# A change to a kernel

A Trainium2 kernel in raw Bass. Each change is traced through the code before it is run; then its result is given, and at the end why.

## The inputs

From the reference program:

~~~python
D_MODEL = 1024
BATCH = 1
SEQ = 2048
DEPTH = 1
D_MIX = D_MODEL
D_MLSTM = D_MIX // 2
N_MLSTM_HEADS = 4
MLSTM_HEAD_DIM = D_MLSTM // N_MLSTM_HEADS
D_CONV = D_MIX - D_MLSTM
CONV_WIDTH = 3
CHUNK = 64
FORGET_BIAS_LO = 3.0
FORGET_BIAS_HI = 6.0
N_GROUPS = 4
EXPERTS_PER_GROUP = 8
N_EXPERTS = N_GROUPS * EXPERTS_PER_GROUP
TOP_K = 2
D_FF_EXPERT = D_MODEL // 2
MOE_BLOCK = 128
RMS_EPS = 1e-6
F_OFF = 4 * D_MLSTM + N_MLSTM_HEADS
D_PROJ = 4 * D_MLSTM + 2 * N_MLSTM_HEADS + 3 * D_CONV
SPLIT_POINTS = (
    D_MLSTM,
    2 * D_MLSTM,
    3 * D_MLSTM,
    4 * D_MLSTM,
    4 * D_MLSTM + N_MLSTM_HEADS,
    4 * D_MLSTM + 2 * N_MLSTM_HEADS,
    4 * D_MLSTM + 2 * N_MLSTM_HEADS + D_CONV,
    4 * D_MLSTM + 2 * N_MLSTM_HEADS + 2 * D_CONV,
)
kernel_name = "hymba_mlstm_shortconv_hmoe_block"
_drawn_inputs = setup_inputs
def setup_inputs(seed: int = 0) -> dict:
    key = jax.random.key(seed)
    ks = jax.random.split(key, 16)
    nrm = jax.random.normal
    x = nrm(ks[0], (BATCH, SEQ, D_MODEL), jnp.float32)
    norm_mix = 1.0 + 0.02 * nrm(ks[1], (DEPTH, D_MODEL), jnp.float32)
    w_in = nrm(ks[2], (DEPTH, D_MODEL, D_PROJ), jnp.float32) * (D_MODEL ** -0.5)
    b_in = 0.01 * nrm(ks[3], (DEPTH, D_PROJ), jnp.float32)
    b_in = b_in.at[:, F_OFF:F_OFF + N_MLSTM_HEADS].add(
        jnp.linspace(FORGET_BIAS_LO, FORGET_BIAS_HI, N_MLSTM_HEADS, dtype=jnp.float32))
    conv_w = nrm(ks[4], (DEPTH, CONV_WIDTH, D_CONV), jnp.float32) * (CONV_WIDTH ** -0.5)
    w_out = nrm(ks[5], (DEPTH, D_MIX, D_MODEL), jnp.float32) * (D_MIX ** -0.5)
    norm_ffn = 1.0 + 0.02 * nrm(ks[6], (DEPTH, D_MODEL), jnp.float32)
    w_group = nrm(ks[7], (DEPTH, D_MODEL, N_GROUPS), jnp.float32) * (D_MODEL ** -0.5)
    b_group = 0.01 * nrm(ks[8], (DEPTH, N_GROUPS), jnp.float32)
    w_expert = nrm(ks[9], (DEPTH, D_MODEL, N_EXPERTS), jnp.float32) * (D_MODEL ** -0.5)
    b_expert = 0.01 * nrm(ks[10], (DEPTH, N_EXPERTS), jnp.float32)
    w_gate = nrm(ks[11], (DEPTH, N_EXPERTS, D_MODEL, D_FF_EXPERT), jnp.float32) * (D_MODEL ** -0.5)
    w_up = nrm(ks[12], (DEPTH, N_EXPERTS, D_MODEL, D_FF_EXPERT), jnp.float32) * (D_MODEL ** -0.5)
    w_down = nrm(ks[13], (DEPTH, N_EXPERTS, D_FF_EXPERT, D_MODEL), jnp.float32) * (D_FF_EXPERT ** -0.5)
    norm_final = 1.0 + 0.02 * nrm(ks[14], (D_MODEL,), jnp.float32)
    return {
        'x': x, 'norm_mix': norm_mix, 'w_in': w_in, 'b_in': b_in, 'conv_w': conv_w,
        'w_out': w_out, 'norm_ffn': norm_ffn, 'w_group': w_group, 'b_group': b_group,
        'w_expert': w_expert, 'b_expert': b_expert, 'w_gate': w_gate, 'w_up': w_up,
        'w_down': w_down, 'norm_final': norm_final,
    }
def setup_inputs(seed=0):
    import zlib
    import numpy as np
    out = dict(_drawn_inputs(seed))
    spreads = {}
    factors = {'b_group': 6.146, 'b_expert': 4.629, 'norm_final': 8.26, 'norm_ffn': 2.729}
    for name, (base, spread) in spreads.items():
        noise = np.random.default_rng([zlib.crc32(name.encode()), seed]).standard_normal(out[name].shape)
        drawn = base * np.exp(spread * noise) if base else spread * noise
        out[name] = jnp.asarray(drawn.astype(out[name].dtype))
    for name, factor in factors.items():
        out[name] = (out[name] * factor).astype(out[name].dtype)
    return out
~~~

## The kernel

This version passes the check below. Parts that the changes do not touch are left out, as marked.

~~~python
import math
from contextlib import ExitStack
import concourse.bass as bass
from concourse import mybir
P = 128
F32 = mybir.dt.float32
I32 = mybir.dt.int32
ALU = mybir.AluOpType
ACT = mybir.ActivationFunctionType
AX = mybir.AxisListType
H = 4
CW = 3
NG, EG = 4, 8
CAP = 160
EPS = 1e-6
NEG = -1e30
def build(nc, x, xT_d, w_slots, channel_d, bias_d, w_out, w_router, late_d, gfin_d, w_gu, w_dn, out):
    _, S, D = x.shape
    NE, FF = w_gu.shape[0], w_dn.shape[1] * 256
    DM = D // 2
    DH = DM // H
    KT = D // P
    NTILE = S // P
    CT = 4
    TB = CT * P
    NB = S // TB
    MT = DM // P
    FT = FF // P
    GATES = 4 * DM
    CONV = GATES + 2 * H
    WC = 256
# ... lines 32 to 39 stand in the diff
    TC = D // TQ
    NR = NG + NE
# ... lines 42 to 46 left out
    x2_d = nc.dram_tensor("x2_rows", (S + CAP, D), F32, kind="Internal").ap()
# ... lines 48 to 50 left out
    with ExitStack() as ctx:
        sems = {}
        def S_(name):
            if name not in sems:
                sems[name] = ctx.enter_context(nc.semaphore(name))
            return sems[name]
        def sb(name, shape, dt=F32):
            return ctx.enter_context(nc.sbuf_tensor(name, shape, dt))
        PROJ = ctx.enter_context(nc.psum_tensor("ps_proj", [P, 2, 512], F32))
        SC = ctx.enter_context(nc.psum_tensor("ps_scores", [P, 512], F32))
        RB = ctx.enter_context(nc.psum_tensor("ps_rows", [P, 512], F32))
        NUM = ctx.enter_context(nc.psum_tensor("ps_num", [P, 2, 512], F32))
# ... lines 63 to 77 left out
        wo = sb("wo", [P, KT, D])
# ... lines 79 to 81 left out
        ones = sb("ones", [P, P])
# ... lines 83 to 101 left out
        yT = sb("yT", [P, KT, TB])
# ... lines 103 to 123 left out
        assert D == 2 * FF and FT == 4
# ... lines 125 to 130 stand in the diff
        slot_no = sb("slot_no", [P, SLOTS])
        JT = 2 * CT
        tokp = sb("tokp", [P, NB + 1, JT])
        rank = sb("rank", [P, NB + 1, JT])
        expert = sb("expert", [P, NB + 1, JT])
        weight = sb("weight", [P, NB + 1, JT])
        before = sb("before", [P, CT + 1, NE])
        tab = sb("tab", [2 * NE, CAP])
        tab4 = sb("tab4", [2 * NE, P])
        pad = sb("pad", [P, 2])
        jcol = sb("jcol", [P, 1])
        idx = sb("idx", [P, NE + 1], I32)
        idx4 = sb("idx4", [P, NE + 1], I32)
        wgt = sb("wgt", [P, NE + 1])
        wgt4 = sb("wgt4", [P, NE + 1])
        total = sb("total", [P, NE])
        item_e = sb("item_e", [P, OVMAX], I32)
        n_over = sb("n_over", [P, 1], I32)
        over_i = sb("over_i", [P, NB * JT], I32)
        over_v = sb("over_v", [P, NB * JT, 2])
# ... lines 151 to 158 left out
        TL = CT // 2
# ... lines 160 to 163 left out
        xT = hnT[:].rearrange("p k t -> p (k t)")[:, 0:KT * CAP].rearrange("p (k t) -> p k t", k=KT)
        sgt = qT[:].rearrange("p k t -> p (k t)")[:, 0:FT * CAP].rearrange("p (k t) -> p k t", k=FT)
        hT = kT[:].rearrange("p k t -> p (k t)")[:, 0:FT * CAP].rearrange("p (k t) -> p k t", k=FT)
# ... lines 167 to 172 stand in the diff
        squares, squares4 = xres[0][:], xres[1][:, 0:TC]
# ... lines 174 to 182 left out
        SPLIT = ["q", "q", "k", "k", "cc", "cx", "cb", "cc", "cx", "cb"]
# ... lines 184 to 260 left out
        VQ = KH * WC
# ... lines 262 to 274 left out
        def v_loaded(b, i):
            if i == 1:
                return S_("w_loaded0"), (b * (SLOTS_B // 2) + 4) * 16
            if i == 6:
# ... lines 279 to 285 stand in the diff
            per = WG if n == OG else WC
# ... lines 287 to 294 left out
        def own_instruction(eng):
            eng.sem_inc(S_("waits_done"), 1)
        block = ctx.enter_context(nc.Block())
        @block.sync
        def _(sp):
# ... lines 300 to 385 left out
            def expert_weights(e, first, k):
                for j in range(NWS):
                    if not first:
                        sp.wait_ge(S_("wgu_used"), (k - 1) * NWS + j + 1)
# ... lines 390 to 397 stand in the diff
            expert_weights(0, True, 0)
            sp.dma_start(gfin, gfin_d.partition_broadcast(P)).then_inc(S_("gfin_loaded"), 16)
# ... lines 400 to 407 stand in the diff
                with sp.If(g * OVS < n):
                    with sp.Fori(0, OVS) as j:
# ... lines 410 to 412 left out
        def _(pe):
# ... lines 414 to 676 left out
            GU = [PROJ[:, 0, :], PROJ[:, 1, :], SC[:], RB[:]]
# ... lines 678 to 715 stand in the diff
                        if half == 0 and f % 2 == 0:
                            pe.wait_ge(S_(f"wd_loaded{f // 2}"), (k + 1) * 16)
# ... lines 718 to 723 stand in the diff
                                       start=(f == 0), stop=(f == FT - 1), tile_position=(0, j * R1))
                    if f % 2 == 1:
# ... lines 726 to 737 stand in the diff
                with pe.If(g * OVS < n):
                    with pe.Fori(0, OVS) as j:
# ... lines 740 to 744 left out
        def _(act):
# ... lines 746 to 846 left out
                store_rows(3)
# ... lines 848 to 861 stand in the diff
                    else:
# ... lines 863 to 885 stand in the diff
                with act.If(g * OVS < n):
                    with act.Fori(0, OVS) as j:
# ... lines 888 to 892 left out
        def _(pool):
            pool.sem_inc(S_("rs2_ready"), 1)
# ... lines 895 to 908 left out
            pool.affine_select(out=ident[:], in_=ident[:], compare_op=ALU.not_equal, fill=1.0, base=0,
                               pattern=[[-1, P]], channel_multiplier=1).then_inc(m, 1)
            pool.affine_select(out=cneg[:], in_=cneg[:], compare_op=ALU.is_ge, fill=NEG, base=0,
                               pattern=[[1, P]], channel_multiplier=-1).then_inc(m, 1)
            pool.affine_select(out=upper[:], in_=upper[:], compare_op=ALU.is_gt, fill=0.0, base=0,
                               pattern=[[1, P]], channel_multiplier=-1).then_inc(m, 1)
            pool.affine_select(out=sel[:], in_=sel[:], compare_op=ALU.not_equal, fill=1.0, base=0,
                               pattern=[[-1, H], [0, P]], channel_multiplier=1).then_inc(m, 1)
            pool.memset(cmask[:].rearrange("h (c t) -> h c t", c=CT)[:, :, 0:1], 0.0).then_inc(m, 1)
# ... lines 918 to 924 stand in the diff
                pool.iota(slot_no[:, P + j * R1:P + (j + 1) * R1], pattern=[[1, R1]], base=P, channel_multiplier=0,
                          allow_small_or_imprecise_dtypes=True).then_inc(rc, 1)
            for j in range(2):
                pool.iota(tokp[:, :, j * CT:(j + 1) * CT], pattern=[[TB, NB + 1], [P, CT]], base=1 - TB,
# ... lines 929 to 944 stand in the diff
                own_instruction(pool)
# ... lines 946 to 1061 left out
            pool.wait_ge(S_("over_cleared"), 16)
            for i in range(2):
# ... lines 1064 to 1073 stand in the diff
                                        bass.IndirectOffsetOnAxis(ap=idx4[:, col:col + 1], axis=0)
# ... lines 1075 to 1085 stand in the diff
            def rows_out(k, col):
                def inverse_rms(j):
# ... lines 1088 to 1115 stand in the diff
                                        ).then_inc(S_("out4_written"), 16)
            def over_slot(k):
                if k > 0:
                    pool.wait_ge(S_("over_stored"), 16 * k)
                    own_instruction(pool)
                pool.indirect_dma_start(over_d, bass.IndirectOffsetOnAxis(ap=over_i[:, k:k + 1], axis=0),
                                        over_v[:, k, :], None
                                        ).then_inc(S_("over_stored"), 16)
# ... lines 1124 to 1138 stand in the diff
                with pool.If(g * OVS < n):
                    with pool.Fori(0, OVS) as j:
# ... lines 1141 to 1149 stand in the diff
                            pool.dma_start(over_l[q * R1:(q + 1) * R1, 1, :], over_d[bass.ds(o * CAP + P, R1)]
                                           ).then_inc(S_("over_loaded"), 16)
                        pool.wait_ge(S_("over_loaded"), 16 * (TQ + 1) * (o + 1))
                        own_instruction(pool)
                        st = S_("over_step")
                        pool.tensor_copy(idx[:, NE:NE + 1], over_l[:, 0, 0:1]).then_inc(st, 1)
                        pool.wait_ge(st, 6 * o + 1)
                        own_instruction(pool)
                        pool.tensor_copy(wgt[:, NE:NE + 1], over_l[:, 0, 1:2]).then_inc(st, 1)
# ... lines 1159 to 1166 left out
                        pool.tensor_tensor(over_l[:, 1, 0:1], over_l[:, 1, 0:1], jcol[:], ALU.add).then_inc(st, 1)
                        pool.wait_ge(st, 6 * o + 5)
                        own_instruction(pool)
                        pool.tensor_copy(idx4[:, NE:NE + 1], over_l[:, 1, 0:1]).then_inc(st, 1)
                        pool.wait_ge(st, 6 * o + 6)
                        own_instruction(pool)
                        gather(k, NE, k)
# ... lines 1174 to 1186 stand in the diff
                dve.wait_ge(S_("rs_ready"), b + 1)
                for t in range(CT):
                    i_ = dve.tensor_scalar(rdiag[:, t, :], ident[:], ssx[:, 2, t:t + 1], None, ALU.mult)
                i_.then_inc(S_("rdiag_ready"), 1)
# ... lines 1191 to 1233 left out
            class Route:
# ... lines 1235 to 1255 left out
                def then(self, ins):
                    self.n += 1
                    ins.then_inc(rt, 1)
                    dve.wait_ge(rt, (self.r + self.t0 // TL) * NSTEP + self.n)
# ... lines 1260 to 1314 left out
                def experts(self, then):
                    e_ = eidx[:].unsqueeze(1).unsqueeze(1).broadcast_to([P, 2, self.T, NE])
                    then(dve.tensor_tensor(self.pr, self.mk, e_, ALU.mult))
                    then(dve.tensor_reduce(self.kept(expert).unsqueeze(3), self.pr, AX.X, ALU.add))
# ... lines 1319 to 1324 left out
                def one_hot(self):
# ... lines 1326 to 1333 left out
                    dve.sem_inc(S_("hot_ready"), 1)
            def route_added(r):
                dve.wait_ge(S_("table_done"), r)
                dve.tensor_tensor(tab[:], tab[:], RB[0:2 * NE, 0:CAP], ALU.add).then_inc(S_("table_added"), 1)
            dve.sem_inc(rt, NSTEP)
            dve.wait_ge(S_("route_consts"), NRC)
            dve.scalar_tensor_tensor(out=pad[:, 1:2], in0=jcol[:], scalar=-float(R1), in1=pad[:, 0:1], op0=ALU.mult,
                                     op1=ALU.add).then_inc(S_("pad_step"), 1)
# ... lines 1342 to 1347 stand in the diff
                    return PROJ[:, n % 2, :]
                E = S_("bank_emptied")
                def sums(r):
# ... lines 1351 to 1787 left out
            def then(ins):
                at[0] += 1
                ins.then_inc(it, 1)
# ... lines 1791 to 1853 stand in the diff
                for half, y in enumerate((STA[:, 1, :], NUM[:, 0, :])):
                    if half == 1:
# ... lines 1856 to 1896 stand in the diff
                    with dve.Fori(0, OVS) as j:
                        i = g * OVS + j + NE
# ... lines 1899 to 1902 left out
    P = 128
# ... lines 1904 to 1920 left out
    gate, up, down = (i[name][0] for name in ("w_gate", "w_up", "w_down"))
# ... lines 1922 to 1948 left out
~~~

## The check

Each version is built for the chip and then run in the instruction-level simulator with its race detector on. The run must end, and the outputs must be finite and agree with the reference within bounds. A version can fail by a data race, a semaphore race, a deadlock, NaN or inf, wrong values, a read of memory that it has not written, or a refusal by the build. The simulator fills memory that was never written with NaN and refuses most reads of bytes that still belong to an earlier tile.

## Change 1, to the kernel above

~~~diff
--- before.py
+++ after.py
@@ -32,8 +32,9 @@
     WG = WC + 2 * H
     SLOTS_B = 14
     E1 = DH + 1
-    OVMAX = (2 * S) // CAP
-    OVS = 5
+    R2 = 16
+    NLARGE, NSMALL = 8, 12
+    OVMAX, OVS = 30, 5
     OVG = OVMAX // OVS
     R1 = CAP - P
     TQ = P // R1
@@ -125,6 +126,10 @@
         zero_f = sb("zero_f", [80, P])
         order = sb("order", [P, EG])
         eidx = sb("eidx", [P, NE])
+        kept_first = sb("kept_first", [P, NE])
+        mtail = sb("mtail", [P, 2])
+        expert_of = sb("expert_of", [P, NE], I32)
+        cap_of = sb("cap_of", [P, NE])
         ksteps = sb("ksteps", [P, 2 * EG])
         item_n = sb("item_n", [P, OVMAX])
         SLOTS = P + TQ * R1
@@ -167,6 +172,22 @@
         yr = xin[0]
         yr4 = xin[1][:, 0:TC]
         routing = ww[0][:]
+        ROUND_ = "LSMSMLSM"
+        kinds = ROUND_ * (NE // len(ROUND_))
+        columns = {"L": P + R1, "M": P + R2, "S": P}
+        first_rank = {"L": 0, "M": NLARGE, "S": NE - NSMALL}
+        assert kinds.count("L") == NLARGE and kinds.count("S") == NSMALL and kinds[0] == "L"
+        rank_of = [first_rank[kinds[k]] + kinds[:k].count(kinds[k]) for k in range(NE)]
+        def no_tail(k):
+            return kinds[:k].count("S") if isinstance(k, int) and k < NE else NSMALL
+        def kind(k):
+            return kinds[k] if isinstance(k, int) else "L"
+        def tails(k):
+            return k - no_tail(k)
+        def parts_before(k):
+            return 3 * k - no_tail(k)
+        def scaled_before(k):
+            return 2 * k - no_tail(k)
         gfin = ww[1][:, 0:D]
         gfin4 = ww[1][:, D:D + TC]
         fo, fo4 = hn2[0][:], hn2[1][:, 0:TC]
@@ -279,7 +300,7 @@
                 return S_("w_loaded1"), (b * (SLOTS_B // 2) + 4) * 16
             return S_(f"v_loaded{i}"), (b + 1) * 16
         NCONST = 2
-        NRC = 12 + 2 * TQ
+        NRC = 14 + 2 * TQ
         OG = 5
         assert w_slots.shape[0] == SLOTS_B
         def slot_weights(n, k, c, w):
@@ -390,8 +411,10 @@
                     sp.dma_start(wgu[j], w_gu[bass.ds(e, 1), j].rearrange("o p n -> p (o n)")).then_inc(
                         S_(f"wgu_loaded{j}"), 16)
                 for j in range(2):
-                    if not first:
-                        sp.wait_ge(S_("wd_used"), (k - 1) * 2 + j + 1)
+                    if not first and kind(k - 1) == "S":
+                        sp.wait_ge(S_("ym_done"), 2 * k)
+                    elif not first:
+                        sp.wait_ge(S_("wd_used"), tails(k - 1) * 2 + j + 1)
                     sp.dma_start(wdh[j], w_dn[bass.ds(e, 1), j].rearrange("o p n -> p (o n)")).then_inc(
                         S_(f"wd_loaded{j}"), 16)
             sp.wait_ge(S_("logits_emptied"), NTILE)
@@ -400,8 +423,10 @@
             for j in range(TQ):
                 sp.dma_start(gfin4[j * R1:(j + 1) * R1], gfin_d[j * TC:(j + 1) * TC].partition_broadcast(R1)
                              ).then_inc(S_("gfin_loaded"), 16)
-            with sp.Fori(1, NE) as k:
-                expert_weights(k, False, k)
+            sp.wait_ge(S_("order_ready"), 1)
+            for k in range(1, NE):
+                e = sp.value_load(expert_of[0:1, rank_of[k]:rank_of[k] + 1], min_val=0, max_val=NE - 1)
+                expert_weights(e, False, k)
             sp.wait_ge(S_("overflow_ready"), 1)
             n = sp.value_load(n_over[0:1, 0:1], min_val=0, max_val=OVMAX)
             with sp.Fori(0, OVG) as g:
@@ -678,38 +703,42 @@
             YM = [STA[:, 1, :], NUM[:, 0, :]]
             YT = NUM[:, 1, 0:TC]
             def x_transposes(k, emptied_items):
-                pe.wait_ge(S_("y_emptied"), 3 * emptied_items)
+                pe.wait_ge(S_("y_emptied"), parts_before(emptied_items))
                 pe.wait_ge(S_("x_gathered"), (k + 1) * 16)
                 for half in range(2):
                     for i in range(4):
                         kt = 4 * half + i
                         mm = pe.transpose(NUM[:, half, i * P:(i + 1) * P], xg[:, kt * P:(kt + 1) * P], ident[:])
                     mm.then_inc(S_("xT_done"), 1)
-                pe.wait_ge(S_("x4_gathered"), (k + 1) * 16)
+                if kind(k) == "S":
+                    return
+                pe.wait_ge(S_("x4_gathered"), (tails(k) + 1) * 16)
                 for c in range(TC // P):
                     mm = pe.transpose(STA[:, 0, c * P:(c + 1) * P], xg4[:, c * P:(c + 1) * P], ident[:])
                 mm.then_inc(S_("xT_done"), 1)
             def gate_up(k):
-                pe.wait_ge(S_("xT_ready"), (k + 1) * 3)
+                n_ = columns[kind(k)]
+                pe.wait_ge(S_("xT_ready"), parts_before(k + 1))
                 pe.wait_ge(S_("hid_ready"), k * 2)
                 order_ = [(kt, m) for kt in range(KT - 2) for m in range(FT)]
                 order_ += [(kt, 2 * half + m) for half in range(2) for kt in (KT - 2, KT - 1) for m in range(2)]
                 for n, (kt, m) in enumerate(order_):
                     if kt % 2 == 0 and m == 0:
                         pe.wait_ge(S_(f"wgu_loaded{kt // 2}"), (k + 1) * 16)
-                    pe.matmul(GU[m][:, 0:CAP], wo[:, kt, m * P:(m + 1) * P], xT[:, kt, :],
+                    pe.matmul(GU[m][:, 0:n_], wo[:, kt, m * P:(m + 1) * P], xT[:, kt, 0:n_],
                               start=(kt == 0), stop=(kt == KT - 1), skip_group_check=True)
-                    mm = pe.matmul(GU[m][:, CAP:2 * CAP], wo[:, kt, FF + m * P:FF + (m + 1) * P],
-                                   xT[:, kt, :], start=False, stop=(kt == KT - 1), skip_group_check=True)
+                    mm = pe.matmul(GU[m][:, CAP:CAP + n_], wo[:, kt, FF + m * P:FF + (m + 1) * P],
+                                   xT[:, kt, 0:n_], start=False, stop=(kt == KT - 1), skip_group_check=True)
                     if kt < KT - 2 and m == FT - 1 and kt % 2 == 1:
                         mm.then_inc(S_("wgu_used"), 1)
                     if kt == KT - 1 and m == 1:
                         mm.then_inc(S_("half_done"), 1)
                 mm.then_inc(S_("wgu_used"), 1)
             def down(k, turned):
+                small = kind(k) == "S"
                 for half in range(2):
                     if half == 1:
-                        pe.wait_ge(S_("xT_ready"), turned * 3)
+                        pe.wait_ge(S_("xT_ready"), parts_before(turned))
                     for f in range(FT):
                         if half == 0 and f % 2 == 0:
                             pe.wait_ge(S_("hid_ready"), 2 * k + f // 2 + 1)
@@ -718,6 +747,8 @@
                         mm = pe.matmul(YM[half], hT[:, f, 0:P], wd[f][:, half * 512:(half + 1) * 512],
                                        start=(f == 0), stop=(f == FT - 1))
                     mm.then_inc(S_("ym_done"), 1)
+                if small:
+                    return
                 for f in range(FT):
                     for j in range(TQ):
                         mm = pe.matmul(YT[j * R1:(j + 1) * R1], hT[:, f, P:CAP], wd[f][:, j * TC:(j + 1) * TC],
@@ -726,12 +757,11 @@
                         mm.then_inc(S_("wd_used"), 1)
             pe.wait_ge(S_("weights_ready"), 1)
             x_transposes(0, 0)
-            with pe.Fori(0, NE - 1) as k:
+            for k in range(NE):
                 gate_up(k)
-                x_transposes(k + 1, k)
-                down(k, k + 2)
-            gate_up(NE - 1)
-            down(NE - 1, NE)
+                if k + 1 < NE:
+                    x_transposes(k + 1, k)
+                down(k, min(k + 2, NE))
             pe.wait_ge(S_("overflow_ready"), 1)
             n = pe.value_load(n_over[0:1, 0:1], min_val=0, max_val=OVMAX)
             with pe.Fori(0, OVG) as g:
@@ -848,14 +878,17 @@
             route_exp(NB + 1, TL)
             def x_turned(k):
                 for half in range(2):
-                    act.wait_ge(S_("xT_done"), k * 3 + half + 1)
+                    act.wait_ge(S_("xT_done"), parts_before(k) + half + 1)
                     act.activation(xT[:, 4 * half:4 * half + 4, 0:P], NUM[:, half, :].rearrange("p (k t) -> p k t", k=4),
                                    ACT.Copy).then_inc(S_("xT_ready"), 1)
-                act.wait_ge(S_("xT_done"), k * 3 + 3)
+                if kind(k) == "S":
+                    return
+                act.wait_ge(S_("xT_done"), parts_before(k) + 3)
                 act.activation(xT[:, :, P:CAP].rearrange("p (j c) i -> p j c i", j=TQ),
                                STA[:, 0, 0:TC].rearrange("p (c j i) -> p j c i", j=TQ, i=R1),
                                ACT.Copy).then_inc(S_("xT_ready"), 1)
             def silu(k):
+                n_ = columns[kind(k)]
                 for half in range(2):
                     if half == 0:
                         act.wait_ge(S_("half_done"), k + 1)
@@ -863,23 +896,24 @@
                         act.wait_ge(S_("wgu_used"), (k + 1) * NWS)
                     for m in (2 * half, 2 * half + 1):
                         src = [PROJ[:, 0, :], PROJ[:, 1, :], SC[:], RB[:]][m]
-                        i_ = act.activation(sgt[:, m, :], src[:, 0:CAP], ACT.Silu)
+                        i_ = act.activation(sgt[:, m, 0:n_], src[:, 0:n_], ACT.Silu)
                     i_.then_inc(S_("silu_ready"), 1)
             def row_squares(k):
-                act.wait_ge(S_("y_emptied"), 3 * k + 2)
+                act.wait_ge(S_("y_emptied"), parts_before(k) + 2)
                 own_instruction(act)
                 act.activation(squares, yr[:], ACT.Square, accum_out=ssy[:, 0:1]).then_inc(S_("ss3_ready"), 1)
-                act.wait_ge(S_("y_emptied"), 3 * k + 3)
+                if kind(k) == "S":
+                    return
+                act.wait_ge(S_("y_emptied"), parts_before(k) + 3)
                 own_instruction(act)
                 act.activation(squares4, yr4, ACT.Square, accum_out=ssy[:, 2:3]).then_inc(S_("ss3_ready"), 1)
             act.wait_ge(S_("weights_ready"), 1)
             x_turned(0)
-            with act.Fori(0, NE - 1) as k:
+            for k in range(NE):
                 silu(k)
-                x_turned(k + 1)
+                if k + 1 < NE:
+                    x_turned(k + 1)
                 row_squares(k)
-            silu(NE - 1)
-            row_squares(NE - 1)
             act.wait_ge(S_("overflow_ready"), 1)
             n = act.value_load(n_over[0:1, 0:1], min_val=0, max_val=OVMAX)
             with act.Fori(0, OVG) as g:
@@ -918,7 +952,7 @@
             pool.wait_ge(m, 17)
             pool.sem_inc(S_("masks_ready"), 1)
             rc = S_("route_consts")
-            for tile, step, base in ((order, -1, EG), (eidx, 1, 0), (ksteps, CAP, CAP), (item_n, 1, 0), (slot_no[:, 0:CAP], 1, 0)):
+            for tile, step, base in ((order, -1, EG), (eidx, 1, 0), (ksteps, CAP, 0), (item_n, 1, 0), (slot_no[:, 0:CAP], 1, 0)):
                 pool.iota(tile[:, :], pattern=[[step, tile.shape[1]]], base=base, channel_multiplier=0,
                           allow_small_or_imprecise_dtypes=True).then_inc(rc, 1)
             for j in range(1, TQ):
@@ -929,16 +963,20 @@
                           channel_multiplier=1, allow_small_or_imprecise_dtypes=True).then_inc(rc, 1)
             pool.iota(pad[:, 0:1], pattern=[[0, 1]], base=S + 1, channel_multiplier=1,
                       allow_small_or_imprecise_dtypes=True).then_inc(rc, 1)
+            pool.iota(kept_first[:], pattern=[[1, NE]], base=0, channel_multiplier=0,
+                      allow_small_or_imprecise_dtypes=True).then_inc(rc, 1)
             pool.memset(zero_f[:], 0.0).then_inc(rc, 1)
             pool.memset(tab[:], 0.0).then_inc(rc, 1)
             pool.memset(before[:], 0.0).then_inc(rc, 1)
             pool.memset(over_pad, 0.0).then_inc(rc, 1)
-            pool.wait_ge(rc, 12 + TQ - 1)
+            pool.wait_ge(rc, 12 + TQ)
             pool.iota(over_pad[:, :, 0:1], pattern=[[1, CAP], [0, 1]], base=S, channel_multiplier=0,
                       allow_small_or_imprecise_dtypes=True).then_inc(rc, 1)
             for j in range(TQ):
-                pool.wait_ge(rc, 12 + TQ + j)
+                pool.wait_ge(rc, 13 + TQ + j)
                 pool.memset(jcol[j * R1:(j + 1) * R1], j).then_inc(rc, 1)
+            pool.wait_ge(rc, NRC - 1)
+            pool.memset(kept_first[:, 0:1], -64.0 * 2 * S).then_inc(rc, 1)
             pool.wait_ge(rc, NRC)
             def norm_scales(b):
                 pool.wait_ge(S_("ss_ready"), (b + 1) * CT)
@@ -1064,10 +1102,12 @@
                 pool.wait_ge(S_(f"hn2_stored{i}"), 16 * NTILE // 2)
                 pool.wait_ge(S_(f"x2_stored{i}"), 16 * NTILE // 2)
             def gather(k, col, turned, tail_after=None):
-                pool.wait_ge(S_("xT_done"), 3 * turned)
+                pool.wait_ge(S_("xT_done"), parts_before(turned))
                 own_instruction(pool)
                 pool.indirect_dma_start(xg[:], None, hn2_d, bass.IndirectOffsetOnAxis(ap=idx[:, col:col + 1], axis=0)
                                         ).then_inc(S_("x_gathered"), 16)
+                if kind(k) == "S":
+                    return
                 if tail_after:
                     pool.wait_ge(S_(tail_after), 1)
                 pool.indirect_dma_start(xg4, None, hn2_d.rearrange("s (j c) -> (s j) c", j=TQ),
@@ -1075,11 +1115,13 @@
                                         ).then_inc(S_("x4_gathered"), 16)
             def rows_in(k, col):
                 pool.wait_ge(S_("x2_written"), 16 * k)
-                pool.wait_ge(S_("x24_written"), 16 * k)
-                pool.wait_ge(S_("out_rows_ready"), 2 * k)
+                pool.wait_ge(S_("x24_written"), 16 * tails(k))
+                pool.wait_ge(S_("out_rows_ready"), scaled_before(k))
                 own_instruction(pool)
                 pool.indirect_dma_start(yr[:], None, x2_d, bass.IndirectOffsetOnAxis(ap=idx[:, col:col + 1], axis=0)
                                         ).then_inc(S_("x2_gathered"), 16)
+                if kind(k) == "S":
+                    return
                 pool.indirect_dma_start(yr4, None, x2_d.rearrange("s (j c) -> (s j) c", j=TQ),
                                         bass.IndirectOffsetOnAxis(ap=idx4[:, col:col + 1], axis=0)
                                         ).then_inc(S_("x24_gathered"), 16)
@@ -1088,28 +1130,32 @@
                     own_instruction(pool)
                     pool.tensor_scalar(rsy[:, 0, j:j + 1], ssy[:, j:j + 1], 1.0 / D, EPS, ALU.mult, ALU.add
                                        ).then_inc(S_("ms3_ready"), 1)
-                    pool.wait_ge(S_("ms3_ready"), 2 * k + j + 1)
+                    pool.wait_ge(S_("ms3_ready"), scaled_before(k) + j + 1)
                     own_instruction(pool)
                     pool.tensor_tensor(rsy[:, 1, j:j + 1], rsy[:, 0, j:j + 1], mhalf[:], ALU.pow
                                        ).then_inc(S_("rs3_ready"), 1)
-                pool.wait_ge(S_("ss3_ready"), 2 * k + 1)
+                small = kind(k) == "S"
+                pool.wait_ge(S_("ss3_ready"), scaled_before(k) + 1)
                 inverse_rms(0)
-                pool.wait_ge(S_("y_emptied"), 3 * k + 3)
+                pool.wait_ge(S_("y_emptied"), parts_before(k + 1))
                 own_instruction(pool)
                 pool.indirect_dma_start(x2_d, bass.IndirectOffsetOnAxis(ap=idx[:, col:col + 1], axis=0), yr[:], None
                                         ).then_inc(S_("x2_written"), 16)
-                pool.indirect_dma_start(x2_d.rearrange("s (j c) -> (s j) c", j=TQ),
-                                        bass.IndirectOffsetOnAxis(ap=idx4[:, col:col + 1], axis=0), yr4, None
-                                        ).then_inc(S_("x24_written"), 16)
-                pool.wait_ge(S_("out_rows_ready"), 2 * k + 1)
+                if not small:
+                    pool.indirect_dma_start(x2_d.rearrange("s (j c) -> (s j) c", j=TQ),
+                                            bass.IndirectOffsetOnAxis(ap=idx4[:, col:col + 1], axis=0), yr4, None
+                                            ).then_inc(S_("x24_written"), 16)
+                pool.wait_ge(S_("out_rows_ready"), scaled_before(k) + 1)
                 pool.wait_ge(S_("out_written"), 16 * k)
                 own_instruction(pool)
                 pool.indirect_dma_start(od, bass.IndirectOffsetOnAxis(ap=idx[:, col:col + 1], axis=0), fo, None
                                         ).then_inc(S_("out_written"), 16)
-                pool.wait_ge(S_("tail_sums_ready"), k + 1)
+                if small:
+                    return
+                pool.wait_ge(S_("tail_sums_ready"), tails(k) + 1)
                 inverse_rms(1)
-                pool.wait_ge(S_("out_rows_ready"), 2 * k + 2)
-                pool.wait_ge(S_("out4_written"), 16 * k)
+                pool.wait_ge(S_("out_rows_ready"), scaled_before(k) + 2)
+                pool.wait_ge(S_("out4_written"), 16 * tails(k))
                 own_instruction(pool)
                 pool.indirect_dma_start(od.rearrange("s (j c) -> (s j) c", j=TQ),
                                         bass.IndirectOffsetOnAxis(ap=idx4[:, col:col + 1], axis=0), fo4, None
@@ -1124,15 +1170,18 @@
             pool.wait_ge(S_("main_rows_ready"), 1)
             gather(0, 0, 0, "items_ready")
             rows_in(0, 0)
-            gather(1, 1, 1)
-            pool.wait_ge(S_("overflow_ready"), 1)
+            pool.wait_ge(S_("sorted_ready"), 1)
+            gather(1, rank_of[1], 1)
             for k in range(NE):
                 if k + 2 < NE:
-                    gather(k + 2, k + 2, k + 2)
-                over_slot(k)
-                rows_out(k, k)
+                    gather(k + 2, rank_of[k + 2], k + 2)
+                if k > 0:
+                    pool.wait_ge(S_("overflow_ready"), 1)
+                    over_slot(k - 1)
+                rows_out(k, rank_of[k])
                 if k + 1 < NE:
-                    rows_in(k + 1, k + 1)
+                    rows_in(k + 1, rank_of[k + 1])
+            over_slot(NE - 1)
             pool.wait_ge(S_("over_stored"), 16 * NB * JT)
             n = pool.value_load(n_over[0:1, 0:1], min_val=0, max_val=OVMAX)
             with pool.Fori(0, OVG) as g:
@@ -1141,9 +1190,9 @@
                         o = g * OVS + j
                         k = o + NE
                         pool.wait_ge(S_("out_written"), 16 * k)
-                        pool.wait_ge(S_("out4_written"), 16 * k)
+                        pool.wait_ge(S_("out4_written"), 16 * tails(k))
                         pool.wait_ge(S_("x2_written"), 16 * k)
-                        pool.wait_ge(S_("x24_written"), 16 * k)
+                        pool.wait_ge(S_("x24_written"), 16 * tails(k))
                         own_instruction(pool)
                         pool.dma_start(over_l[:, 0, :], over_d[bass.ds(o * CAP, P)]).then_inc(S_("over_loaded"), 16)
                         for q in range(TQ):
@@ -1174,13 +1223,13 @@
                         rows_in(k, NE)
                         rows_out(k, NE)
                     pool.wait_ge(S_("out_written"), 16 * (g * OVS + OVS + NE))
-                    pool.wait_ge(S_("out4_written"), 16 * (g * OVS + OVS + NE))
+                    pool.wait_ge(S_("out4_written"), 16 * (g * OVS + OVS + NE - NSMALL))
                     pool.wait_ge(S_("x2_written"), 16 * (g * OVS + OVS + NE))
-                    pool.wait_ge(S_("x24_written"), 16 * (g * OVS + OVS + NE))
+                    pool.wait_ge(S_("x24_written"), 16 * (g * OVS + OVS + NE - NSMALL))
             pool.wait_ge(S_("out_written"), 16 * NE)
-            pool.wait_ge(S_("out4_written"), 16 * NE)
+            pool.wait_ge(S_("out4_written"), 16 * (NE - NSMALL))
             pool.wait_ge(S_("x2_written"), 16 * NE)
-            pool.wait_ge(S_("x24_written"), 16 * NE)
+            pool.wait_ge(S_("x24_written"), 16 * (NE - NSMALL))
         @block.vector
         def _(dve):
             def norm_diagonals(b):
@@ -1342,6 +1391,13 @@
             dve.wait_ge(S_("pad_step"), 1)
             dve.tensor_scalar(pad[:, 1:2], pad[:, 1:2], float(P), None, ALU.add).then_inc(S_("pad_step"), 1)
             dve.wait_ge(S_("pad_step"), 2)
+            dve.tensor_scalar(mtail[:, 0:1], pad[:, 1:2], float(S + 1 + P + R2), None, ALU.is_lt
+                              ).then_inc(S_("pad_step"), 1)
+            dve.tensor_scalar(mtail[:, 1:2], pad[:, 1:2], -1.0, None, ALU.add).then_inc(S_("pad_step"), 1)
+            dve.wait_ge(S_("pad_step"), 4)
+            dve.tensor_scalar(mtail[:, 1:2], mtail[:, 1:2], float(TQ), jcol[:, 0:1], ALU.mult, ALU.add
+                              ).then_inc(S_("pad_step"), 1)
+            dve.wait_ge(S_("pad_step"), 5)
             with dve.Fori(0, NB) as b:
                 def done(n):
                     dve.wait_ge(S_("proj_done"), b * NU + n + 1)
@@ -1791,63 +1847,112 @@
                 dve.wait_ge(it, at[0])
             dve.wait_ge(S_("table_turned"), 1)
             none, none4 = routing[:, 0:NE], routing[:, NE:2 * NE]
+            scratch = yT[:].rearrange("p k t -> p (k t)")
+            perm3 = scratch[:, 0:NE * NE].rearrange("p (r e) -> p r e", e=NE)
+            prod3 = scratch[:, NE * NE:2 * NE * NE].rearrange("p (r e) -> p r e", e=NE)
+            at_ = 2 * NE * NE
+            by_e = [scratch[:, at_ + i * NE:at_ + (i + 1) * NE] for i in range(8)]
+            main_e, tail_e, wgt_e, wgt4_e, key, rank_e, sorted_, less = by_e
             then(dve.tensor_scalar(none, SC[:, 0:NE], 0.0, pad[:, 0:1], ALU.is_equal, ALU.mult))
-            then(dve.scalar_tensor_tensor(out=idx[:, 0:NE], in0=SC[:, 0:NE], scalar=-1.0, in1=none, op0=ALU.add,
+            then(dve.scalar_tensor_tensor(out=idx[:, 0:1], in0=SC[:, 0:1], scalar=-1.0, in1=none[:, 0:1], op0=ALU.add,
                                           op1=ALU.add))
             dve.sem_inc(S_("main_rows_ready"), 1)
             then(dve.tensor_scalar(none4, SC[:, 2 * NE:3 * NE], 0.0, pad[:, 1:2], ALU.is_equal, ALU.mult))
             then(dve.scalar_tensor_tensor(out=none4, in0=SC[:, 2 * NE:3 * NE], scalar=-1.0, in1=none4, op0=ALU.add,
                                           op1=ALU.add))
-            then(dve.tensor_scalar(idx4[:, 0:NE], none4, float(TQ), jcol[:, 0:1], ALU.mult, ALU.add))
+            then(dve.tensor_scalar(idx4[:, 0:1], none4[:, 0:1], float(TQ), jcol[:, 0:1], ALU.mult, ALU.add))
             dve.sem_inc(S_("items_ready"), 1)
-            then(dve.tensor_copy(wgt[:, 0:NE], SC[:, NE:2 * NE]))
-            then(dve.tensor_copy(wgt4[:, 0:NE], SC[:, 3 * NE:4 * NE]))
+            then(dve.scalar_tensor_tensor(out=main_e, in0=SC[:, 0:NE], scalar=-1.0, in1=none, op0=ALU.add, op1=ALU.add))
+            then(dve.tensor_copy(wgt_e, SC[:, NE:2 * NE]))
+            then(dve.tensor_copy(wgt4_e, SC[:, 3 * NE:4 * NE]))
             then(dve.tensor_copy(total[:], STA[:, 0, 0:NE]))
             dve.sem_inc(S_("weights_ready"), 1)
-            for half in (early, last):
-                half.experts(then)
-            kk = EG * 2
-            nov, ovend, offs = routing[:, 64:96], routing[:, 96:128], routing[:, 128:160]
-            sums, ends, isov = routing[:, 160:192], routing[:, 192:192 + OVMAX], routing[:, 224:256]
-            big = routing[:, 256:256 + NB * JT * NE]
-            over = big[:, 0:NE * kk].rearrange("p (e k) -> p e k", k=kk)
-            then(dve.tensor_tensor(over, total[:].unsqueeze(2).broadcast_to([P, NE, kk]),
-                                   ksteps[:].unsqueeze(1).broadcast_to([P, NE, kk]), ALU.is_gt))
-            then(dve.tensor_reduce(nov.unsqueeze(2), over, AX.X, ALU.add))
-            then(dve.tensor_tensor_scan(ovend, ones[:, 0:NE], nov, 0.0, ALU.mult, ALU.add))
-            then(dve.tensor_copy(n_over[:], ovend[:, NE - 1:NE]))
-            then(dve.tensor_tensor(offs, ovend, nov, ALU.subtract))
-            then(dve.tensor_scalar(offs, offs, float(CAP), -float(CAP), ALU.mult, ALU.add))
-            ov2 = big[:, 0:OVMAX * NE].rearrange("p (k e) -> p k e", e=NE)
-            then(dve.tensor_tensor(ov2, ovend.unsqueeze(1).broadcast_to([P, OVMAX, NE]),
-                                   item_n[:].unsqueeze(2).broadcast_to([P, OVMAX, NE]), ALU.is_le))
-            then(dve.tensor_reduce(ends.unsqueeze(2), ov2, AX.X, ALU.add))
-            then(dve.tensor_scalar(item_e[:], ends, float(NE - 1), None, ALU.min))
-            ohe = big.rearrange("p (i e) -> p i e", e=NE)
-            mine = [t_[:, 1:NB + 1].rearrange("p b i -> p (b i)") for t_ in (expert, rank, weight, tokp)]
-            then(dve.tensor_tensor(ohe, mine[0].unsqueeze(2).broadcast_to([P, NB * JT, NE]),
-                                   eidx[:].unsqueeze(1).broadcast_to([P, NB * JT, NE]), ALU.is_equal))
-            then(dve.tensor_tensor(ohe, ohe, offs.unsqueeze(1).broadcast_to([P, NB * JT, NE]), ALU.mult))
-            then(dve.tensor_reduce(sums.unsqueeze(2), ohe, AX.X, ALU.add))
-            then(dve.tensor_tensor(sums, sums, mine[1], ALU.add))
-            then(dve.tensor_scalar(sums, sums, pad[:, 0:1], None, ALU.subtract))
-            SHIFT = S + 1 - OVMAX * CAP
-            then(dve.tensor_scalar(sums, sums, float(SHIFT), None, ALU.add))
-            then(dve.tensor_scalar(isov, mine[1], float(CAP), None, ALU.is_ge))
-            then(dve.tensor_tensor(sums, sums, isov, ALU.mult))
-            then(dve.tensor_scalar(sums, sums, pad[:, 0:1], float(-SHIFT), ALU.add, ALU.add))
-            then(dve.tensor_copy(over_i[:], sums))
-            then(dve.tensor_scalar(over_v[:, :, 0], mine[3], -1.0, None, ALU.add))
-            then(dve.tensor_copy(over_v[:, :, 1], mine[2]))
-            dve.sem_inc(S_("overflow_ready"), 1)
+            by_r = [P, NE, NE]
+            then(dve.scalar_tensor_tensor(out=key, in0=total[:], scalar=64.0, in1=kept_first[:], op0=ALU.mult,
+                                          op1=ALU.subtract))
+            then(dve.tensor_tensor(perm3, key.unsqueeze(1).broadcast_to(by_r), key.unsqueeze(2).broadcast_to(by_r),
+                                   ALU.is_gt))
+            then(dve.tensor_reduce(rank_e.unsqueeze(2), perm3, AX.X, ALU.add))
+            then(dve.tensor_tensor(perm3, rank_e.unsqueeze(1).broadcast_to(by_r), eidx[:].unsqueeze(2).broadcast_to(by_r),
+                                   ALU.is_equal))
+            def by_rank(values, n, out_):
+                some = [P, n, NE]
+                then(dve.tensor_tensor(prod3[:, 0:n], perm3[:, 0:n], values.unsqueeze(1).broadcast_to(some), ALU.mult))
+                then(dve.tensor_reduce(out_.unsqueeze(2), prod3[:, 0:n], AX.X, ALU.add))
+            NT = NE - NSMALL
+            by_rank(eidx[:], NE, sorted_)
+            then(dve.tensor_copy(expert_of[:], sorted_))
+            dve.sem_inc(S_("order_ready"), 1)
+            by_rank(main_e, NE, sorted_)
+            then(dve.tensor_copy(idx[:, 1:NE], sorted_[:, 1:NE]))
+            then(dve.tensor_scalar(tail_e, none4, float(TQ), jcol[:, 0:1], ALU.mult, ALU.add))
+            by_rank(tail_e, NT, sorted_[:, 0:NT])
+            mid = sorted_[:, NLARGE:NT]
+            then(dve.tensor_scalar(mid, mid, mtail[:, 1:2], mtail[:, 0:1], ALU.subtract, ALU.mult))
+            then(dve.tensor_scalar(mid, mid, mtail[:, 1:2], None, ALU.add))
+            then(dve.tensor_copy(idx4[:, 1:NT], sorted_[:, 1:NT]))
+            dve.sem_inc(S_("sorted_ready"), 1)
+            by_rank(wgt_e, NE, wgt[:, 0:NE])
+            by_rank(wgt4_e, NT, wgt4[:, 0:NT])
+            mid4 = wgt4[:, NLARGE:NT]
+            then(dve.tensor_scalar(mid4, mid4, mtail[:, 0:1], None, ALU.mult))
+            then(dve.tensor_scalar(less, rank_e, float(NT), float(R2), ALU.is_lt, ALU.mult))
+            then(dve.tensor_scalar(cap_of[:], rank_e, float(NLARGE), float(R1 - R2), ALU.is_lt, ALU.mult))
+            then(dve.scalar_tensor_tensor(out=cap_of[:], in0=cap_of[:], scalar=float(P), in1=less, op0=ALU.add,
+                                          op1=ALU.add))
+            def overflow_rows():
+                for half in (early, last):
+                    half.experts(then)
+                kk = EG * 2
+                nov, ovend, offs = routing[:, 64:96], routing[:, 96:128], routing[:, 128:160]
+                sums, ends, isov = routing[:, 160:192], routing[:, 192:192 + OVMAX], routing[:, 224:256]
+                big = routing[:, 256:256 + NB * JT * NE]
+                cap_row = less
+                over = big[:, 0:NE * kk].rearrange("p (e k) -> p e k", k=kk)
+                then(dve.tensor_tensor(nov, total[:], cap_of[:], ALU.subtract))
+                then(dve.tensor_tensor(over, nov.unsqueeze(2).broadcast_to([P, NE, kk]),
+                                       ksteps[:].unsqueeze(1).broadcast_to([P, NE, kk]), ALU.is_gt))
+                then(dve.tensor_reduce(nov.unsqueeze(2), over, AX.X, ALU.add))
+                then(dve.tensor_tensor_scan(ovend, ones[:, 0:NE], nov, 0.0, ALU.mult, ALU.add))
+                then(dve.tensor_copy(n_over[:], ovend[:, NE - 1:NE]))
+                then(dve.tensor_tensor(offs, ovend, nov, ALU.subtract))
+                then(dve.scalar_tensor_tensor(out=offs, in0=offs, scalar=float(CAP), in1=cap_of[:], op0=ALU.mult,
+                                              op1=ALU.subtract))
+                ov2 = big[:, 0:OVMAX * NE].rearrange("p (k e) -> p k e", e=NE)
+                then(dve.tensor_tensor(ov2, ovend.unsqueeze(1).broadcast_to([P, OVMAX, NE]),
+                                       item_n[:].unsqueeze(2).broadcast_to([P, OVMAX, NE]), ALU.is_le))
+                then(dve.tensor_reduce(ends.unsqueeze(2), ov2, AX.X, ALU.add))
+                then(dve.tensor_scalar(item_e[:], ends, float(NE - 1), None, ALU.min))
+                ohe = big.rearrange("p (i e) -> p i e", e=NE)
+                mine = [t_[:, 1:NB + 1].rearrange("p b i -> p (b i)") for t_ in (expert, rank, weight, tokp)]
+                by_i = [P, NB * JT, NE]
+                then(dve.tensor_tensor(ohe, mine[0].unsqueeze(2).broadcast_to(by_i), eidx[:].unsqueeze(1).broadcast_to(by_i),
+                                       ALU.is_equal))
+                then(dve.tensor_tensor(prod3, ohe, cap_of[:].unsqueeze(1).broadcast_to(by_i), ALU.mult))
+                then(dve.tensor_reduce(cap_row.unsqueeze(2), prod3, AX.X, ALU.add))
+                then(dve.tensor_tensor(prod3, ohe, offs.unsqueeze(1).broadcast_to(by_i), ALU.mult))
+                then(dve.tensor_reduce(sums.unsqueeze(2), prod3, AX.X, ALU.add))
+                then(dve.tensor_tensor(sums, sums, mine[1], ALU.add))
+                then(dve.tensor_scalar(sums, sums, pad[:, 0:1], None, ALU.subtract))
+                SHIFT = S + 1 - OVMAX * CAP
+                then(dve.tensor_scalar(sums, sums, float(SHIFT), None, ALU.add))
+                then(dve.tensor_tensor(isov, mine[1], cap_row, ALU.is_ge))
+                then(dve.tensor_tensor(sums, sums, isov, ALU.mult))
+                then(dve.tensor_scalar(sums, sums, pad[:, 0:1], float(-SHIFT), ALU.add, ALU.add))
+                then(dve.tensor_copy(over_i[:], sums))
+                then(dve.tensor_scalar(over_v[:, :, 0], mine[3], -1.0, None, ALU.add))
+                then(dve.tensor_copy(over_v[:, :, 1], mine[2]))
+                dve.sem_inc(S_("overflow_ready"), 1)
             def hidden(k):
+                n_ = columns[kind(k)]
                 for half in range(2):
                     dve.wait_ge(S_("silu_ready"), 2 * k + half + 1)
                     for m in (2 * half, 2 * half + 1):
                         src = [PROJ[:, 0, :], PROJ[:, 1, :], SC[:], RB[:]][m]
-                        i_ = dve.tensor_tensor(hT[:, m, :], sgt[:, m, :], src[:, CAP:2 * CAP], ALU.mult)
+                        i_ = dve.tensor_tensor(hT[:, m, 0:n_], sgt[:, m, 0:n_], src[:, CAP:CAP + n_], ALU.mult)
                     i_.then_inc(S_("hid_ready"), 1)
             def rows_finished(k, col):
+                small = kind(k) == "S"
                 dve.wait_ge(S_("ym_done"), 2 * k + 1)
                 dve.wait_ge(S_("x2_gathered"), 16 * k + 16)
                 own_instruction(dve)
@@ -1856,41 +1961,46 @@
                         dve.wait_ge(S_("ym_done"), 2 * k + 2)
                         own_instruction(dve)
                     h_ = yr[:, half * 512:(half + 1) * 512]
-                    dve.scalar_tensor_tensor(out=h_, in0=y, scalar=wgt[:, bass.ds(col, 1)], in1=h_, op0=ALU.mult,
+                    dve.scalar_tensor_tensor(out=h_, in0=y, scalar=wgt[:, col:col + 1], in1=h_, op0=ALU.mult,
                                              op1=ALU.add).then_inc(S_("y_emptied"), 1)
-                dve.wait_ge(S_("wd_used"), 2 * k + 2)
-                dve.wait_ge(S_("x24_gathered"), 16 * k + 16)
-                own_instruction(dve)
-                dve.scalar_tensor_tensor(out=yr4, in0=NUM[:, 1, 0:TC], scalar=wgt4[:, bass.ds(col, 1)], in1=yr4,
-                                         op0=ALU.mult, op1=ALU.add).then_inc(S_("y_emptied"), 1)
-                dve.wait_ge(S_("rs3_ready"), 2 * k + 1)
+                if not small:
+                    dve.wait_ge(S_("wd_used"), 2 * tails(k) + 2)
+                    dve.wait_ge(S_("x24_gathered"), 16 * tails(k) + 16)
+                    own_instruction(dve)
+                    dve.scalar_tensor_tensor(out=yr4, in0=NUM[:, 1, 0:TC], scalar=wgt4[:, col:col + 1], in1=yr4,
+                                             op0=ALU.mult, op1=ALU.add).then_inc(S_("y_emptied"), 1)
+                dve.wait_ge(S_("rs3_ready"), scaled_before(k) + 1)
                 dve.wait_ge(S_("out_written"), 16 * k)
                 own_instruction(dve)
                 dve.scalar_tensor_tensor(out=fo, in0=yr[:], scalar=rsy[:, 1, 0:1], in1=gfin, op0=ALU.mult,
                                          op1=ALU.mult).then_inc(S_("out_rows_ready"), 1)
+                if small:
+                    return
                 ts = S_("tail_step")
-                dve.wait_ge(S_("ss3_ready"), 2 * k + 2)
+                dve.wait_ge(S_("ss3_ready"), scaled_before(k) + 2)
                 own_instruction(dve)
                 for j in range(TQ):
                     i_ = dve.tensor_copy(parts[:, j:j + 1], ssy[j * R1:(j + 1) * R1, 2:3])
                 i_.then_inc(ts, 1)
-                dve.wait_ge(ts, 2 * k + 1)
+                dve.wait_ge(ts, 2 * tails(k) + 1)
                 own_instruction(dve)
                 dve.tensor_reduce(parts[:, TQ:TQ + 1], parts[:, 0:TQ], AX.X, ALU.add).then_inc(ts, 1)
-                dve.wait_ge(ts, 2 * k + 2)
+                dve.wait_ge(ts, 2 * tails(k) + 2)
                 own_instruction(dve)
                 for j in range(TQ):
                     i_ = dve.tensor_copy(ssy[j * R1:(j + 1) * R1, 1:2], parts[:, TQ:TQ + 1])
                 i_.then_inc(S_("tail_sums_ready"), 1)
-                dve.wait_ge(S_("rs3_ready"), 2 * k + 2)
-                dve.wait_ge(S_("out4_written"), 16 * k)
+                dve.wait_ge(S_("rs3_ready"), scaled_before(k) + 2)
+                dve.wait_ge(S_("out4_written"), 16 * tails(k))
                 own_instruction(dve)
                 dve.scalar_tensor_tensor(out=fo4, in0=yr4, scalar=rsy[:, 1, 1:2], in1=gfin4, op0=ALU.mult,
                                          op1=ALU.mult).then_inc(S_("out_rows_ready"), 1)
             dve.wait_ge(S_("gfin_loaded"), 16 * (1 + TQ))
-            with dve.Fori(0, NE) as k:
+            for k in range(NE):
                 hidden(k)
-                rows_finished(k, k)
+                rows_finished(k, rank_of[k])
+                if k == 0:
+                    overflow_rows()
             n = dve.value_load(n_over[0:1, 0:1], min_val=0, max_val=OVMAX)
             with dve.Fori(0, OVG) as g:
                 with dve.If(g * OVS < n):
~~~

### Trace

1. Hunks in order.
 - Constants: `OVMAX` from 25 to 30, `R2 = 16`, `NLARGE, NSMALL = 8, 12`.
 - Tiles: `kept_first`, `mtail`, `expert_of`, `cap_of`, together under 500 bytes a partition. Helpers: `kinds`, `rank_of`, `tails`, `parts_before`, `scaled_before`. `NRC` grows by 2.
 - SP: expert number from `expert_of`; `wd` waits on `ym_done` after an S item.
 - PE and ACT: unrolled loops, no tail for S, widths 160/144/128.
 - Pool: new constants, `ksteps` base 0, tails skipped for S, overflow stores moved one item later.
 - DVE: `mtail`, sorting in `yT`, overflow computation after item 0, tails skipped for S.

2. Counts. "LSMSMLSM" has 2 L, 3 M and 3 S; four rounds give 8, 12 and 12, so the assert holds. Ranks start at 0, 8 and 20. `parts_before(1)`=3, `parts_before(2)`=6-1=5, `parts_before(3)`=9-1=8, `parts_before(32)`=96-12=84. Each item adds 3 or 2 to `xT_done`, `xT_ready` and `y_emptied`, which agrees. `scaled_before` adds 2 or 1 to `ss3_ready`, `rs3_ready`, `ms3_ready` and `out_rows_ready`; those too agree with the skipped tails.

3. `route_consts`. Increments: 5 iotas, 3 for `slot_no`, 2 for `tokp`, 1 `pad`, 1 `kept_first`, 4 memsets, total 16 = `12 + TQ`. The `over_pad` iota makes 17 = `13 + TQ + 0`. Four chained `jcol` memsets make 21 = `NRC - 1`, and the last memset 22 = `NRC`. It waits for 21, so the iota and the memset of `kept_first` column 0 are ordered.

4. Sorting. `key` is 64·total − e, and for expert 0 it is 64·total + 262144. The largest is 393216, exact in fp32. Keys are distinct, so ranks are a permutation, and expert 0 always has rank 0. In the first `perm3`, the last axis carries the rival's key and the middle axis the own key, so the sum counts larger keys. The second `perm3[r, e]` is rank[e]==r, and `by_rank` sums over e. Item 0 uses column 0, written before `main_rows_ready` and `items_ready` from expert 0. Sorted writes go to columns 1 onward, disjoint from the Pool's early read.

5. Does the sort read PSUM after it is given away? `main_e`, `wgt_e`, `wgt4_e` and `total` are copied before `dve.sem_inc(S_("weights_ready"), 1)`, and PE waits for that before overwriting SC and STA. `tail_e` reads `none4` in SBUF. Every step goes through `then`, which waits for completion, so the same-engine dependence that the Trainium skill's VectorE page warns about is covered. Scratch ends at 2·1024+8·32=2304 of `yT`'s 8·512=4096 elements. Whether another view lies on `yT` in this phase is left out.

6. M tails. `pad[:,1]` is S+1+128+(p mod 32); `mtail[:,0]` is 1 for p mod 32 < 16, and `mtail[:,1]` is (S+128+p mod 32)·4+jcol, the dummy row's index. `mid` becomes the true index or the dummy. Two pointer scalars share fp32. Largest dummy row is S+159, inside `x2_d`'s S+160 rows. `down` for M still reads `hT[:, f, P:CAP]`, 32 columns, while `hidden` writes 16. Is the other half unwritten? Item 0 is L and writes all 160, and those values remain. They are finite, `mid4` sets their weights to 0, and they end in dummy rows.

7. PE and PSUM. `gate_up` for n_=144 writes 0:144 and 160:304 of a bank; the gate's `start` clears the bank's bits and the up half's first write overwrites. `x_transposes(k+1, k)` waits `parts_before(k)`, so NUM is emptied of item k-1. `down` half 1 waits `parts_before(k+2)`, so ACT has read both NUM halves. For k=31 no transposes run; `hid_ready` 63 comes from `hidden(31)`, after `rows_finished(30)` on DVE, a strict FIFO. STA[:,1] is therefore emptied.

8. `wd` reuse. After S item k-1, SP waits `ym_done` 2k: both halves of items 0..k-1. With no tail that is the last reader, and MATMULs complete in order. After a tailed item, `tails(k-1)*2+j+1` matches `wd_used`. First overflow item: k=32 symbolic, so `kind` gives "L"; item 31 is M, and tails(31)=31-12=19 both ways.

9. Pool against the others, first trips. `gather(0)`, `rows_in(0)`, then `sorted_ready`, signalled by DVE before it needs Pool. `gather(1, 20)` waits `xT_done` 3, from transposes of item 0. k=0: `gather(2)` waits 5, supplied by `x_transposes(1,0)`. `rows_out(0)` pairs with `rows_finished(0)`; DVE gets `rs3_ready` 1 and 2 and only then runs `overflow_rows`. k=1: `gather(3)` waits 8; `x_transposes(2,1)` needs `y_emptied` 3, already there. Then `overflow_ready` comes without another Pool step. A middle trip, k=6 (S): `parts_before(6)`=18-2=16, tails(6)=4; `rows_in` waits `x24_written` 64, the four tails of items 0, 2, 4 and 5. The last, k=31, waits `x24_written` 19·16. Final waits are 20·16. No cycle.

10. Buffers of skipped tails. `yr4` is regathered only after `x24_written` of all earlier tails and `out_rows_ready` including `fo4`. `fo4` waits `out4_written` 16·tails(k). `xg4` is refilled after `xT_done` of earlier items. `yr` for an S item follows `x2_written`, and ACT's squares lie behind `rs3_ready`, on which DVE's `fo` waits. `ssy` is protected by the same chain.

11. Overflow. Caps: rank<8 gives 16+128+16=160, rank<20 gives 144, else 128. `ksteps` 0,160,… against total−cap counts ceilings. `offs`=base·160−cap and `isov` is rank≥cap. Most items: expert 0 empty, 7·161+12·145=2867, leaving 1229 for 9 smalls at 129: 28 items, within 30. `ends` occupies 192:222, before `isov` at 224; `ov2` 960 of `big`'s 1024. `over_slot` runs 31 times in the loop and once after, total 32 = `NB * JT`. The sizes of `over_d` and `over_pad` are left out.

12. Does moving `half.experts` behind item 0 meet clobbered `mk` or `pr`? The earlier code ran it beside the `xT` and `sgt` writes, after `weights_ready`. Newly earlier writers include `hT`, `fo`, `fo4`, `squares` and `parts`. Where Route's views lie is left out, so no fault can be shown.

13. SP issues 31 unrolled `value_load`s of `expert_of` after `order_ready`, which follows the finished copy. Register supply for them is not shown; the Trainium skill does not say.

14. Weighing: no printed line gives a fault. The riskiest new accesses are the stale `hT` columns of M items, closed by `kinds[0] == "L"` and `mid4`, and `wd` reuse after S, closed by `ym_done` 2·k. What stays open are unseen aliases and registers. The forecast is a pass.

Verdict before the run: it passes the check (chance of passing: 72 in 100).

### Result

The version passed the check. It also gave the right result on a Trainium2 chip.

## Why change 1 passed

A near version failed with a semaphore race:

~~~text
SemaphoreRace: SP (I-14914) waits for semaphore $141 wd_used >= 3, which can be met by PE (I-5726) (incremented it to 3) and also by PE (I-5729) (incremented it to 4): on hardware the wait may pass after either.
~~~

From that version to this one:

~~~diff
--- before.py
+++ after.py
@@ -412,6 +412,8 @@
                         S_(f"wgu_loaded{j}"), 16)
                 for j in range(2):
-                    if not first:
-                        sp.wait_ge(S_("wd_used"), (k - 1) * 2 + j + 1)
+                    if not first and kind(k - 1) == "S":
+                        sp.wait_ge(S_("ym_done"), 2 * k)
+                    elif not first:
+                        sp.wait_ge(S_("wd_used"), tails(k - 1) * 2 + j + 1)
                     sp.dma_start(wdh[j], w_dn[bass.ds(e, 1), j].rearrange("o p n -> p (o n)")).then_inc(
                         S_(f"wd_loaded{j}"), 16)
@@ -745,9 +747,6 @@
                         mm = pe.matmul(YM[half], hT[:, f, 0:P], wd[f][:, half * 512:(half + 1) * 512],
                                        start=(f == 0), stop=(f == FT - 1))
-                        if small and half == 1 and f == 1:
-                            mm.then_inc(S_("wd_used"), 1)
                     mm.then_inc(S_("ym_done"), 1)
                 if small:
-                    pe.sem_inc(S_("wd_used"), 1)
                     return
                 for f in range(FT):
@@ -1966,5 +1965,5 @@
                                              op1=ALU.add).then_inc(S_("y_emptied"), 1)
                 if not small:
-                    dve.wait_ge(S_("wd_used"), 2 * k + 2)
+                    dve.wait_ge(S_("wd_used"), 2 * tails(k) + 2)
                     dve.wait_ge(S_("x24_gathered"), 16 * tails(k) + 16)
                     own_instruction(dve)
~~~

The easiest place to break was the reload of `wdh[j]` after an S item. Such an item returns from `down` before the tail matmuls, so it has no closing `wd_used` increments.

The near version supplied two: one on the matmul under `if small and half == 1 and f == 1`, and one through `pe.sem_inc(S_("wd_used"), 1)`. Item 0 (L) brings the count to 2. Item 1 (S) then gives 3 and 4, and SP's wait for k = 2, j = 0 is `(k - 1) * 2 + j + 1` = 3. The message names exactly that wait and two PE increments, to 3 and to 4, which by this count are these two.

The Trainium skill's PSUM page gives the rule: an increment on an engine instruction fires at completion, but a sequencer instruction waits only for dispatch. The `sem_inc` may therefore land first. Even a count of 4 would not prove the last matmul finished. On a chip the weights could be overwritten under unfinished matmuls (not run).

This version drops both increments and waits `sp.wait_ge(S_("ym_done"), 2 * k)`. `ym_done` is raised by `mm.then_inc` on the last matmul of each half, and the TensorE page has matmuls complete in order. After S there is no later reader of `wd`. `tails(k - 1)` and `2 * tails(k) + 2` keep the other `wd_used` waits in step.

The trace in hindsight. The forecast was right. Step 8 decided it: it tied reuse after an S item to `ym_done` 2k, the last reader and in-order matmuls, which is the risk that the near version's run exposes. Step 14 names it again. The recounted numbers hold: 84 parts, 22 constants, 20 tails, 28 overflow items.

Step 5 (other views on `yT`), step 11 (sizes of `over_d` and `over_pad`), step 12 (Route's views) and step 13 (registers for 31 loads) rested on left-out lines or open questions. The simulator pass shows no fault from them in this run, and the build settles the registers. The right result on the chip is a separate, single observation.

To carry over. When some items skip the matmuls that signalled a buffer free, check that the replacement wait counts increments attached to the last reading matmul or a later one, not a trailing `sem_inc` on the PE queue with no wait or drain before it. Then recount every other wait on the old semaphore.
